# Latent normalisation statistics: per-quarter column sums and single-row broadcast matmuls in place of the per-token form, with the intermediates kept in the modulation row buffers

A Trainium2 kernel in raw Bass, reviewed for correctness before it was run.

## The reference

~~~python
import jax
import jax.numpy as jnp
from jax import lax
import numpy as np
D_MODEL = 1024
BATCH = 1
SEQ = 512
DEPTH = 2
GRID_W = 64
CTX_LEN = 256
N_MIXERS = 2
N_CONV_LAYERS = (DEPTH + 1) // 2
N_NA_LAYERS = DEPTH // 2
CONV_WIDTH = 31
NA_HEADS = 16
NA_HEAD_DIM = D_MODEL // NA_HEADS
NA_KH = 8
NA_KW = 16
NA_KB_W = 2 * NA_KW
NA_NCB = GRID_W // NA_KW
D_FF = ((8 * D_MODEL // 3 + 127) // 128) * 128
FFN_CONV_WIDTH = 3
N_MOD = 6
RMS_EPS = 1e-6
LN_EPS = 1e-5
NEG_INF = -1e30
kernel_name = 'hybrid_conv_natten_dit_block'
def rms_norm(x, g):
    xf = x.astype(jnp.float32)
    y = xf * lax.rsqrt(jnp.mean(xf * xf, axis=-1, keepdims=True) + RMS_EPS)
    return (y * g.astype(jnp.float32)).astype(x.dtype)
def layer_norm(x, g, b):
    xf = x.astype(jnp.float32)
    xc = xf - jnp.mean(xf, axis=-1, keepdims=True)
    y = xc * lax.rsqrt(jnp.mean(xc * xc, axis=-1, keepdims=True) + LN_EPS)
    return (y * g.astype(jnp.float32) + b.astype(jnp.float32)).astype(x.dtype)
def depthwise_conv(x, w):
    width = w.shape[0]
    pad = width // 2
    return lax.conv_general_dilated(
        x, w[:, None, :].astype(x.dtype), window_strides=(1,),
        padding=[(pad, width - 1 - pad)], dimension_numbers=('NWC', 'WIO', 'NWC'),
        feature_group_count=x.shape[-1])
def ada_mod(cond, w, b):
    m = jax.nn.silu(cond) @ w + b
    return jnp.split(m[..., None, :], N_MOD, axis=-1)
def modulate(h, shift, scale):
    return h * (1 + scale) + shift
def conformer_conv(h, w_pw1, b_pw1, w_dw, b_dw, ln_g, ln_b, w_pw2, b_pw2):
    u = h @ w_pw1 + b_pw1
    a, g = jnp.split(u, 2, axis=-1)
    u = a * jax.nn.sigmoid(g)
    u = depthwise_conv(u, w_dw) + b_dw
    u = jax.nn.silu(layer_norm(u, ln_g, ln_b))
    return u @ w_pw2 + b_pw2
def conv_ffn(h, w_up, w_dw, b_dw, w_down):
    u = h @ w_up
    gate, val = jnp.split(u, 2, axis=-1)
    gate = depthwise_conv(gate, w_dw) + b_dw
    return (jax.nn.gelu(gate) * val) @ w_down
def na_column_tables():
    qcol = np.arange(GRID_W).reshape(NA_NCB, NA_KW)
    kstart = np.clip(np.arange(NA_NCB) * NA_KW - NA_KW // 2, 0, GRID_W - NA_KB_W)
    kcol = kstart[:, None] + np.arange(NA_KB_W)[None, :]
    c0 = np.clip(qcol - NA_KW // 2, 0, GRID_W - NA_KW)
    kc = kcol[:, None, :]
    in_win = (kc >= c0[:, :, None]) & (kc < c0[:, :, None] + NA_KW)
    rel_idx = np.clip(kc - qcol[:, :, None] + NA_KW - 1, 0, 2 * NA_KW - 2)
    return kcol, in_win, rel_idx
def na_mixer(a_lat, a_ctx, w_qkv, w_o, rpb, with_ctx_queries):
    b, n, d = a_lat.shape
    rows = n // GRID_W
    kh = min(NA_KH, rows)
    scale = NA_HEAD_DIM ** -0.5
    qkv = (a_lat @ w_qkv).reshape(b, rows, GRID_W, 3, NA_HEADS, NA_HEAD_DIM)
    q_grid, k_grid, v_grid = qkv[..., 0, :, :], qkv[..., 1, :, :], qkv[..., 2, :, :]
    kv_c = (a_ctx @ w_qkv[:, d:]).reshape(b, a_ctx.shape[1], 2, NA_HEADS, NA_HEAD_DIM)
    k_c, v_c = kv_c[..., 0, :, :], kv_c[..., 1, :, :]
    kcol, in_win, rel_idx = na_column_tables()
    rpb_cols = jnp.where(jnp.asarray(in_win)[None, None],
                         rpb.astype(jnp.float32)[:, :, rel_idx], NEG_INF)
    n_loc = kh * NA_KB_W
    def attend_row(r):
        r0 = jnp.clip(r - kh // 2, 0, rows - kh)
        k_slab = lax.dynamic_slice_in_dim(k_grid, r0, kh, axis=1)[:, :, kcol]
        v_slab = lax.dynamic_slice_in_dim(v_grid, r0, kh, axis=1)[:, :, kcol]
        q_row = lax.dynamic_index_in_dim(q_grid, r, axis=1, keepdims=False).reshape(
            b, NA_NCB, NA_KW, NA_HEADS, NA_HEAD_DIM)
        row_rel = r0 + jnp.arange(kh) - r + (NA_KH - 1)
        bias = jnp.transpose(jnp.take(rpb_cols, row_rel, axis=1), (0, 2, 3, 1, 4))
        s_loc = jnp.einsum('bnqhd,bknjhd->bhnqkj', q_row, k_slab,
                           preferred_element_type=jnp.float32) * scale + bias
        s_ctx = jnp.einsum('bnqhd,bchd->bhnqc', q_row, k_c,
                           preferred_element_type=jnp.float32) * scale
        s = jnp.concatenate([s_loc.reshape(b, NA_HEADS, NA_NCB, NA_KW, n_loc), s_ctx], axis=-1)
        p = jax.nn.softmax(s, axis=-1).astype(v_grid.dtype)
        p_loc = p[..., :n_loc].reshape(b, NA_HEADS, NA_NCB, NA_KW, kh, NA_KB_W)
        o = (jnp.einsum('bhnqkj,bknjhd->bnqhd', p_loc, v_slab)
             + jnp.einsum('bhnqc,bchd->bnqhd', p[..., n_loc:], v_c))
        return o.reshape(b, GRID_W, d)
    o_lat = lax.map(attend_row, jnp.arange(rows))
    y_lat = jnp.moveaxis(o_lat, 0, 1).reshape(b, n, d) @ w_o
    y_ctx = None
    if with_ctx_queries:
        q_c = (a_ctx @ w_qkv[:, :d]).reshape(b, a_ctx.shape[1], NA_HEADS, NA_HEAD_DIM)
        s = jnp.einsum('bqhd,bkhd->bhqk', q_c, k_c, preferred_element_type=jnp.float32) * scale
        p = jax.nn.softmax(s, axis=-1).astype(v_c.dtype)
        y_ctx = jnp.einsum('bhqk,bkhd->bqhd', p, v_c).reshape(b, a_ctx.shape[1], d) @ w_o
    return y_lat, y_ctx
def setup_inputs(seed: int = 0) -> dict:
    key = jax.random.key(seed)
    ks = iter(jax.random.split(key, 32))
    D, F = D_MODEL, D_FF
    def nrm(shape, s):
        return jax.random.normal(next(ks), shape, jnp.float32) * s
    def gain(shape):
        return 1.0 + nrm(shape, 0.05)
    return {
        'x': nrm((BATCH, SEQ, D), 1.0),
        'c': nrm((BATCH, D), 1.0),
        'ctx': nrm((BATCH, CTX_LEN, D), 1.0),
        'c_ctx': nrm((D,), 1.0),
        'mod_w': nrm((DEPTH, D, N_MOD * D), 0.5 * D ** -0.5),
        'mod_b': nrm((DEPTH, N_MOD * D), 0.02),
        'mix_pre_g': gain((DEPTH, D)),
        'mix_post_g': gain((DEPTH, D)),
        'ffn_pre_g': gain((DEPTH, D)),
        'ffn_post_g': gain((DEPTH, D)),
        'cv_w_pw1': nrm((N_CONV_LAYERS, D, 2 * D), D ** -0.5),
        'cv_b_pw1': nrm((N_CONV_LAYERS, 2 * D), 0.02),
        'cv_w_dw': nrm((N_CONV_LAYERS, CONV_WIDTH, D), CONV_WIDTH ** -0.5),
        'cv_b_dw': nrm((N_CONV_LAYERS, D), 0.02),
        'cv_ln_g': gain((N_CONV_LAYERS, D)),
        'cv_ln_b': nrm((N_CONV_LAYERS, D), 0.02),
        'cv_w_pw2': nrm((N_CONV_LAYERS, D, D), D ** -0.5),
        'cv_b_pw2': nrm((N_CONV_LAYERS, D), 0.02),
        'na_w_qkv': nrm((N_NA_LAYERS, D, 3 * D), D ** -0.5),
        'na_w_o': nrm((N_NA_LAYERS, D, D), D ** -0.5),
        'na_rpb': nrm((N_NA_LAYERS, NA_HEADS, 2 * NA_KH - 1, 2 * NA_KW - 1), 0.5),
        'ffn_w_up': nrm((DEPTH, D, 2 * F), D ** -0.5),
        'ffn_w_dw': nrm((DEPTH, FFN_CONV_WIDTH, F), FFN_CONV_WIDTH ** -0.5),
        'ffn_b_dw': nrm((DEPTH, F), 0.02),
        'ffn_w_down': nrm((DEPTH, F, D), F ** -0.5),
    }
def reference(x, c, ctx, c_ctx, mod_w, mod_b, mix_pre_g, mix_post_g, ffn_pre_g, ffn_post_g,
              cv_w_pw1, cv_b_pw1, cv_w_dw, cv_b_dw, cv_ln_g, cv_ln_b, cv_w_pw2, cv_b_pw2,
              na_w_qkv, na_w_o, na_rpb, ffn_w_up, ffn_w_dw, ffn_b_dw, ffn_w_down):
    h_ctx = ctx
    for i in range(DEPTH):
        last = i == DEPTH - 1
        j = i // N_MIXERS
        use_na = (i % N_MIXERS) == 1
        sh1, sc1, g1, sh2, sc2, g2 = ada_mod(c, mod_w[i], mod_b[i])
        csh1, csc1, cg1, csh2, csc2, cg2 = ada_mod(c_ctx, mod_w[i], mod_b[i])
        a_lat = modulate(rms_norm(x, mix_pre_g[i]), sh1, sc1)
        need_ctx = use_na or not last
        a_ctx = modulate(rms_norm(h_ctx, mix_pre_g[i]), csh1, csc1) if need_ctx else None
        if use_na:
            y_lat, y_ctx = na_mixer(a_lat, a_ctx, na_w_qkv[j], na_w_o[j], na_rpb[j], not last)
        else:
            cv = (cv_w_pw1[j], cv_b_pw1[j], cv_w_dw[j], cv_b_dw[j],
                  cv_ln_g[j], cv_ln_b[j], cv_w_pw2[j], cv_b_pw2[j])
            y_lat = conformer_conv(a_lat, *cv)
            y_ctx = None if last else conformer_conv(a_ctx, *cv)
        x = x + g1 * rms_norm(y_lat, mix_post_g[i])
        ffn = (ffn_w_up[i], ffn_w_dw[i], ffn_b_dw[i], ffn_w_down[i])
        f_lat = conv_ffn(modulate(rms_norm(x, ffn_pre_g[i]), sh2, sc2), *ffn)
        x = x + g2 * rms_norm(f_lat, ffn_post_g[i])
        if not last:
            h_ctx = h_ctx + cg1 * rms_norm(y_ctx, mix_post_g[i])
            f_ctx = conv_ffn(modulate(rms_norm(h_ctx, ffn_pre_g[i]), csh2, csc2), *ffn)
            h_ctx = h_ctx + cg2 * rms_norm(f_ctx, ffn_post_g[i])
    return x
_drawn_inputs = setup_inputs
def setup_inputs(seed=0):
    import zlib
    import numpy as np
    out = dict(_drawn_inputs(seed))
    spreads = {}
    factors = {'mix_pre_g': 2.71,
     'mix_post_g': 2.726,
     'ffn_post_g': 2.815,
     'cv_b_pw1': 8.0,
     'cv_b_dw': 3.941,
     'cv_ln_g': 2.868,
     'cv_ln_b': 7.479,
     'cv_b_pw2': 4.441,
     'ffn_b_dw': 7.896}
    for name, (base, spread) in spreads.items():
        noise = np.random.default_rng([zlib.crc32(name.encode()), seed]).standard_normal(out[name].shape)
        drawn = base * np.exp(spread * noise) if base else spread * noise
        out[name] = jnp.asarray(drawn.astype(out[name].dtype))
    for name, factor in factors.items():
        out[name] = (out[name] * factor).astype(out[name].dtype)
    return out
~~~

## The kernel before

This version passed the check below.

Parts that the change does not touch are left out, as marked.

~~~python
from contextlib import ExitStack
import concourse.bass as bass
from concourse import mybir
F32 = mybir.dt.float32
F32R = mybir.dt.float32r
ALU = mybir.AluOpType
ACT = mybir.ActivationFunctionType
ds = bass.ds
P = 128
COMPACT = ("ffn_l", "att_l", "out_l")
POOL_CONV = 2
RING = 4
NEG_INF = -1e30
RMS_EPS = 1e-6
LN_EPS = 1e-5
GRID_W, NA_KH, NA_KW = 64, 8, 16
KB_W = 2 * NA_KW
LAT, CTX = "lat", "ctx"
def col_starts():
    return [min(max(n * NA_KW - NA_KW // 2, 0), GRID_W - KB_W) for n in range(GRID_W // NA_KW)]
class Phase:
    def __init__(self, name, kind, side, iters, kts, src, ring=RING, lo="pool", acc_evacs=0, width=P):
# ... lines 23 to 48 left out
def build(nc, x, ctx, mod_w, cv_w_pw1, cv_w_pw2, na_w_qkv, na_w_o, ffn_w_up, ffn_w_down, na_rpb,
          vectors, ident_in, mask_in, out):
    L, D = x.shape
    C = ctx.shape[0]
    N = {LAT: L, CTX: C}
    KD = D // P
    F = ffn_w_down.shape[1]
    KF = F // P
    MOD = 6 * KD
    TAPS = vectors["cv_w_dw"].shape[0] // KD
    PADC = TAPS // 2
    HEAD_D = 64
    NB = GRID_W // NA_KW
    SCALE = HEAD_D ** -0.5
    RPB_ROWS, RPB_COLS = na_rpb.shape[2], na_rpb.shape[3]
    RPB_HEAD = RPB_ROWS * RPB_COLS
    HEADS = na_rpb.shape[1]
    RUN = (NA_KH - 1) * RPB_COLS + NA_KW + KB_W
    STARTS = col_starts()
    WIN = NA_KH * KB_W
    OFFS = [STARTS[n] - NA_KW * n for n in range(NB)]
    at, rows = {}, 0
    for name, ap in vectors.items():
        at[name] = rows
        rows += ap.shape[0]
    VT = (rows + P - 1) // P
    def w_cols(w, r0, kt, c, width=P):
        return w[r0:r0 + kt * P, ds(c, width)].rearrange("(k p) n -> p k n", p=P)
    CHUNK = 4 * P
    DOWN_K = [8, 7, 7]
    DOWN_R = [0, 8, 15]
    phases = {}
    def phase(name, kind, side, iters, kts, src, **kw):
        phases[name] = Phase(name, kind, side, iters, kts, src, **kw)
    def add_ada(name, layer, m0, tiles):
        phase(name, "ada", None, tiles // 8, [KD // 4] * 8,
# ... lines 85 to 115 left out
    add_up("up1", LAT, 1)
    add_down("down1", LAT, 1)
    INIT_EVACS = VT + 2 * KD
    order = list(phases.values())
    lay_out_counts(order, INIT_EVACS)
    following = {a.name: b for a, b in zip(order, order[1:])}
    stack = ExitStack()
    with stack:
        def sb(name, cols, dt=F32, on=stack):
            return on.enter_context(nc.sbuf_tensor(name, [P, cols], dt))
        def sem(name):
            return stack.enter_context(nc.semaphore(name))
        X = {LAT: sb("x_lat", KD * L), CTX: sb("x_ctx", KD * C)}
        raw = [sb(f"w_raw{i}", KD * P) for i in range(RING)]
        whi = [sb(f"w_hi{i}", KD * P, F32R) for i in range(RING)]
        wlo = [sb(f"w_lo{i}", KD * P, F32R) for i in range(RING)]
        vec = sb("vectors", VT * P)
        mod = sb("modulation", 2 * 2 * MOD)
        drv = sb("derived", 2 * 2 * 4 * KD)
        ident = sb("ident", P)
        ones = sb("ones", P)
        cond = sb("cond", 2 * KD)
        acc = {LAT: sb("feature_sum_lat", L), CTX: sb("feature_sum_ctx", C)}
        rowmax = [sb(f"row_max{i}", 1) for i in range(2)]
        negmax = [sb(f"neg_max{i}", 1) for i in range(2)]
        rowsum = [sb(f"row_sum{i}", 1) for i in range(2)]
        spacer, negmax_credit = sb("spacer", 1), sb("credit", 1)
        root_t, inv_t = sb("root_by_token", L // P), sb("inverse_by_token", L // P)
        pool_spacer, act_spacer = sb("pool_spacer", 1), sb("act_spacer", 1)
        rowinv = [sb(f"row_inv{i}", 1) for i in range(2)]
        with ExitStack() as g:
            gate_in = [sb(f"gate_in{i}", L + 2, on=g) for i in range(1)]
            gate = [sb(f"gate{i}", L, on=g) for i in range(1)]
        with ExitStack() as g:
            sq = [sb(f"sq{i}", L, on=g) for i in range(2)]
        with ExitStack() as g:
            probs1, probsT1 = sb("probs1", 512, on=g), sb("probs_t1", 512, on=g)
        ada_row = [sb(f"ada_row{i}", P) for i in range(2)]
        keep = sb("scratch_room", 2 * L + 8)
        Hhi, Hlo, Yh, SQ = {}, {}, {}, {}
        for side in (LAT, CTX):
            with ExitStack() as g:
                Hhi[side] = sb(f"h_hi_{side}", KD * N[side], F32R, on=g)
                Hlo[side] = sb(f"h_lo_{side}", KD * N[side], F32R, on=g)
            with ExitStack() as g:
                Yh[side] = sb(f"y_{side}", KD * N[side], on=g)
                SQ[side] = sb(f"squares_{side}", KD * N[side], on=g)
            sb(f"h_room_{side}", 2 * KD * N[side])
        with ExitStack() as g:
            tok = sb("x_by_token", (L + C) // P * D, on=g)
            vec_rows = sb("vector_rows", VT * P, on=g)
            rpb_rows = sb("rpb_rows", RPB_HEAD, on=g)
            rpb_back = sb("rpb_backwards", RPB_HEAD, on=g)
        UW = {s: N[s] + 2 * PADC for s in N}
        with ExitStack() as g:
            U, V, Yb, Ghi, Glo = {}, {}, {}, {}, {}
            with ExitStack() as h:
                U[LAT] = sb("u_lat", KD * UW[LAT], on=h)
            with ExitStack() as h:
                Yb[LAT] = sb("yb_lat", KD * L, on=h)
            sb("u_room", KD * UW[LAT], on=g)
            V[LAT] = sb("v_lat", KD * L, on=g)
            with ExitStack() as h:
                U[CTX] = sb("u_ctx", KD * UW[CTX], on=h)
                V[CTX] = sb("v_ctx", KD * C, on=h)
                glu_a = [sb(f"glu_a{i}", L, on=h) for i in range(2)]
# ... lines 182 to 206 left out
        bank = [stack.enter_context(nc.psum_tensor(f"bank{i}", [P, 512], F32)) for i in range(8)]
        STAT, RINV = bank[4], bank[6]
        FIRST = [bank[i] for i in (2, 3, 4, 6)]
        SCORES = [[bank[5], bank[6]], [bank[0], bank[1]]]
        TURNED = [bank[7], bank[2]]
        V_TURNED = bank[3]
        ADA_T = [bank[5], bank[7]]
        table_dram = nc.dram_tensor("padded_rpb", (NA_KW + na_rpb.shape[1] * RPB_HEAD + NA_KW,), F32,
                                    kind="Internal").ap()
        w_in = [sem(f"w_in{i}") for i in range(RING)]
        w_hi = sem("w_hi")
# ... lines 218 to 231 left out
        mods = sem("mods")
        stat = sem("stat")
        rms = sem("rms")
        spread = sem("spread")
# ... lines 236 to 268 left out
        def vcol(name, i):
            return vec[:, ds(at[name] + i, 1)]
        def window(ap, n, r0, r1):
            return ap.rearrange("p (r c) -> p r c", c=GRID_W)[:, r0:r1, STARTS[n]:STARTS[n] + KB_W]
        def mod_cols(side, layer, part):
# ... lines 274 to 337 left out
        FFN_CUTS = (1, 5, 6, 10)
        block = stack.enter_context(nc.Block())
        @block.sync
        def _(sp):
            def load(ph, it, j, first):
                s = ph.slot(j)
                if first and j < ph.ring:
# ... lines 345 to 352 left out
                sp.dma_start(raw[s][:, 0:kt * ph.width].rearrange("p (k n) -> p k n", n=ph.width),
                             ph.src(it, j)).then_inc(w_in[s], 16)
            def tables(it, j, first):
                if not (first and j == 0):
                    sp.wait_ge(bias_rdy, it * 4 + 2 * j)
# ... lines 358 to 362 left out
                for hp in range(2):
                    src = bass.AP(tensor=table_dram.tensor, offset=it * (4 * RPB_HEAD) + (2 * j + hp) * RPB_HEAD,
                                  ap=[[RPB_COLS, P // NA_KW], [1, NA_KW], [1, RUN]])
                    sp.dma_start(table[0][:, hp * RUN:(hp + 1) * RUN], src).then_inc(tab_in, 16)
            for ph in order:
                def body(it, first):
                    for j in range(ph.per):
                        load(ph, it, j, first)
# ... lines 371 to 385 left out
        def _(pool):
            pool.memset(ones[:, :], 1.0).then_inc(ones_s, 1)
            for t in ada_row:
                pool.memset(t[:, :], 0.0).then_inc(row_z, 1)
            pool.memset(acc[CTX][:, 0:NA_KW], 0.0).then_inc(zeros_s, 1)
            def lo_of(ph, it, j):
                s, kt = ph.slot(j), ph.kts[j]
# ... lines 393 to 406 left out
            def lo_first(ph, prev):
                n = min(prev.ring, ph.ring) if prev.split and prev.lo == ph.lo else 0
                for j in range(n, ph.ring):
                    lo_of(ph, 0, j)
            def add_up(side, base, tile, src, waits):
                waits()
                pool.wait_ge(summed, tile + (base + 1))
                pool.tensor_tensor(acc[side][:, :], acc[side][:, :], src, ALU.add).then_inc(summed, 1)
            pool.wait_ge(evac, INIT_EVACS)
            pool.wait_ge(rpb_out, 16)
# ... lines 417 to 454 left out
            def conv_sums(side, name, c0):
                base = sum0[name]
                pool.memset(acc[side][:, :], 0.0).then_inc(summed, 1)
                by_dve = KD if side == CTX else KD - POOL_CONV
                with pool.Fori(0, by_dve) as m:
# ... lines 460 to 464 left out
            def y_phase(name, prev, stat_read):
                ph = phases[name]
                side, n, base = ph.side, N[ph.side], sum0[name]
                pool.wait_ge(stat, stat_read)
                pool.memset(acc[side][:, :], 0.0).then_inc(summed, 1)
                if ph.lo == "pool":
                    lo_first(ph, phases[prev])
# ... lines 472 to 501 left out
            def head_bias(m, hp):
                if hp == 0:
                    pool.wait_ge(tab_in, m * 32 + 32)
                for n in range(NB):
                    run = table[0][:, hp * RUN:(hp + 1) * RUN]
                    rel = bass.AP(tensor=run.tensor, offset=run.offset + RUN - 1 - NA_KW - OFFS[n],
                                  ap=[list(run.ap[0]), [-RPB_COLS, NA_KH], [-1, KB_W]])
                    mk = mask[:, n * KB_W:(n + 1) * KB_W]
                    mk = bass.AP(tensor=mk.tensor, offset=mk.offset, ap=[list(mk.ap[0]), [0, NA_KH], [1, KB_W]])
                    ins = pool.tensor_tensor(
                        bias[hp][:, n * 512:n * 512 + 256].rearrange("p (k j) -> p k j", j=KB_W),
# ... lines 513 to 522 left out
            def qkv_body(it, last):
                for j in range(ph.per):
                    lo_ahead(ph, it, j, last)
                    mj = j // 3
                    if j % 3 == 2 and not (isinstance(it, int) and it == 0 and mj == 0):
                        for hp in range(2):
                            pool.wait_ge(s_max, it * 16 + (8 * mj - 8 + 7 + hp + 2))
# ... lines 530 to 535 left out
        def _(act):
            act.dma_start(ident[:, :], ident_in).then_inc(cst_in, 16)
            loads = 0
            for name, ap in vectors.items():
                r, n = at[name], ap.shape[0]
                done = 0
                while done < n:
                    p = (r + done) % P
                    k = min(n - done, P - p)
                    t = (r + done) // P
                    act.dma_start(vec_rows[p:p + k, t * P:(t + 1) * P], ap[done:done + k, :]).then_inc(v_in, 16)
                    done += k
                    loads += 1
# ... lines 549 to 554 left out
            for start in (0, NA_KW + rpb_size):
                act.dma_start(table_dram[start:start + NA_KW].rearrange("(a n) -> a n", a=1),
                              acc[CTX][0:1, 0:NA_KW]).then_inc(pad_in, 16)
            act.dma_start(rpb_rows[0:HEADS, :], na_rpb[0].rearrange("h a b -> h (a b)")).then_inc(rpb_in, 16)
            def hi_of(ph, it, j, first):
                s, kt = ph.slot(j), ph.kts[j]
                act.wait_ge(w_in[s], it * (16 * ph.per // ph.ring) + (ph.landed0[s] + 16 * (j // ph.ring + 1)))
                if first and j < ph.ring:
                    if ph.reader0[s]:
                        act.wait_ge(blk, ph.reader0[s])
                else:
                    act.wait_ge(blk, it * ph.per + (ph.blk0 + j - ph.ring + 1))
                act.activation(whi[s][:, 0:kt * P], raw[s][:, 0:kt * P], ACT.Copy).then_inc(w_hi, 1)
            def hi_ahead(ph, it, j, last):
                nj, nit, nph = j + ph.ring, it, ph
                if nj >= ph.per:
                    nj -= ph.per
                    if last:
                        nph, nit = following.get(ph.name), 0
                        if nph is None or not nph.split or nj >= nph.ring:
                            return
                        hi_of(nph, 0, nj, True)
                        return
                    nit = it + 1
                hi_of(nph, nit, nj, False)
            def hi_first(ph, prev):
                n = min(prev.ring, ph.ring) if prev.split else 0
                for j in range(n, ph.ring):
                    hi_of(ph, 0, j, True)
            def root(ch, stage, eps):
                act.wait_ge(stat, ch.stat0 + stage)
                w = ch.n // P if ch.compact else ch.n
                act.activation((root_t if ch.compact else RINV)[:, 0:w], STAT[:, 0:w], ACT.Sqrt, bias=eps,
                               scale=1.0 / D).then_inc(rms, 1)
            def square_of(ch, t, j):
                tile = ds(t * (2 * ch.n) + j * ch.n, ch.n)
                act.activation(SQ[ch.side][:, tile], X[ch.side][:, tile], ACT.Square).then_inc(x_sq, 1)
            def square_updated(ch, t, j):
                act.wait_ge(x_up, t * 2 + (ch.up0 + j + 1))
                square_of(ch, t, j)
            def hi_h(ch, t, j):
                act.wait_ge(t_rdy, t * 2 + (ch.h0 + j + 1))
                tile = ds(t * (2 * ch.n) + j * ch.n, ch.n)
                act.activation(Hhi[ch.side][:, tile], SQ[ch.side][:, tile],
                               ACT.Identity, bias=mod[:, ds(t * 2 + (ch.pre[1] + j), 1)]).then_inc(h_hi, 1)
            evs = 0
            for t in range(VT):
                act.wait_ge(turned, evs + 1)
                act.activation(vec[:, t * P:(t + 1) * P], FIRST[evs % 4][:, 0:P], ACT.Copy).then_inc(evac, 1)
                evs += 1
            act.wait_ge(evac, VT)
            act.activation(cond[:, :], vec[:, at["c"]:at["c"] + 2 * KD], ACT.Silu).then_inc(cond_s, 1)
            def read_inputs():
                nonlocal evs
                for side in (CTX, LAT):
                    for k in range(KD):
                        act.wait_ge(turned, evs + 1)
                        act.activation(X[side][:, k * N[side]:(k + 1) * N[side]], FIRST[evs % 4][:, 0:N[side]],
                                       ACT.Copy).then_inc(evac, 1)
# ... lines 614 to 641 left out
            def ada_phase(name, layer, m0, cuts=(), hooks=None):
# ... lines 643 to 645 left out
                def body(it, last):
                    for u in range(2):
                        act.wait_ge(blk, it * 8 + (ph.blk0 + 4 * u + 4))
                        for g in range(4):
                            r = slice(32 * g, 32 * g + 2)
                            ins = act.activation(ada_row[u][r, :], bank[u][r, 0:P], ACT.Copy)
                        ins.then_inc(row_out, 1)
                        act.wait_ge(ada_tr, it * 2 + (c0 + u + 1))
# ... lines 654 to 660 left out
            def ln_square(ch, t, j):
                i = 0 if ch.side == CTX else 1
                act.wait_ge(centred, t * 2 + (i * KD + j + 1))
                tile = ds(t * (2 * ch.n) + j * ch.n, ch.n)
                act.activation(SQ[ch.side][:, tile], V[ch.side][:, tile], ACT.Square).then_inc(x_sq, 1)
            def ln_silu(ch, t, j):
                act.wait_ge(t_rdy, t * 2 + (ch.h0 + j + 1))
# ... lines 668 to 792 left out
            def pt_copy(m, t):
# ... lines 794 to 796 left out
                act.activation(probsT[t % 2][:, :], TURNED[t % 2][:, :], ACT.Copy).then_inc(pt_ev, 1)
            def by_rows(ap):
                return ap.rearrange("p (n r c) -> p r n c", n=NB, c=NA_KW)
            def o_tile(t, m):
                return t[:, ds(m * L, L)].rearrange("p (r n c) -> p r n c", n=NB, c=NA_KW)
            def attend(m, ahead):
# ... lines 803 to 810 left out
                act.activation(o_tile(Ohi, m), by_rows(bank[4][:, :]), ACT.Copy).then_inc(o_hi, 1)
            act.activation(negmax_credit[:, :], ident[:, 0:1], ACT.Copy).then_inc(pt_ev, 1)
            take_pair(0, 0, False)
            with act.Fori(0, ph.iters - 2) as it:
                attend(it * 2, lambda: take_pair(it, 1, False))
                attend(it * 2 + 1, lambda: take_pair(it + 1, 0, False))
            for it in (ph.iters - 2, ph.iters - 1):
                last = it == ph.iters - 1
                attend(it * 2, lambda: take_pair(it, 1, last))
                attend(it * 2 + 1, lambda: None if last else take_pair(it + 1, 0, True))
            y_phase("o", "qkv")
            post_now(al)
# ... lines 823 to 832 left out
        def _(dve):
            def lo_of(ph, it, j):
                s, kt = ph.slot(j), ph.kts[j]
                dve.wait_ge(w_hi, it * ph.per + (ph.spl0 + j + 1))
                dve.tensor_tensor(wlo[s][:, 0:kt * P], raw[s][:, 0:kt * P],
                                  whi[s][:, 0:kt * P].bitcast(F32), ALU.subtract).then_inc(w_lo, 1)
            dve.memset(negmax[0][:, :], 0.0).then_inc(gate_cv, 1)
            dve.memset(negmax[1][:, :], 0.0).then_inc(g_rdy, 1)
            dve.memset(rowmax[0][:, :], 0.0).then_inc(prod, 1)
            dve.memset(rowmax[1][:, :], 0.0).then_inc(prod, 1)
            dve.memset(rowinv[0][:, :], 0.0).then_inc(s_max, 1)
            dve.memset(spacer[:, :], 0.0).then_inc(s_max, 1)
            dve.memset(rowinv[1][:, :], 0.0).then_inc(o_lo, 1)
            def gains(side, layer, kinds):
                for kind in kinds:
                    part = {0: 1, 1: 2, 2: 4, 3: 5}[kind]
                    g = {0: "mix_pre_g", 1: "mix_post_g", 2: "ffn_pre_g", 3: "ffn_post_g"}[kind]
                    c0 = mod_cols(side, layer, part)
                    d0 = drv_col0(side, layer, kind)
                    v0 = at[g] + layer * KD
                    dve.scalar_tensor_tensor(drv[:, d0:d0 + KD], mod[:, c0:c0 + KD],
                                             1.0 if kind in (0, 2) else 0.0, vec[:, v0:v0 + KD],
                                             ALU.add, ALU.mult).then_inc(mods, 1)
            dve.wait_ge(rpb_in, 16)
            dve.tensor_copy(rpb_back[0:HEADS, :], rpb_rows[0:HEADS, ::-1]).then_inc(rpb_rev, 1)
            dve.wait_ge(evac, VT)
            def recip(ch, stage):
                dve.wait_ge(rms, ch.rms0 + stage)
                if ch.compact:
                    dve.reciprocal(inv_t[:, 0:ch.n // P], root_t[:, 0:ch.n // P]).then_inc(rcp, 1)
                    dve.wait_ge(spread, ch.spread0 + stage)
                else:
                    dve.reciprocal(RINV[:, 0:ch.n], RINV[:, 0:ch.n]).then_inc(rcp, 1)
                    dve.wait_ge(rcp, ch.rms0 + stage)
            def update_pair(ch, t):
                n, s = ch.n, ch.side
                for j in range(2):
                    y = ch.Y[:, ds(t * (2 * n) + j * n, n)]
                    dve.scalar_tensor_tensor(y, y, drv[:, ds(t * 2 + (ch.gain + j), 1)], RINV[:, 0:n],
                                             ALU.mult, ALU.mult).then_inc(y_sc, 1)
                for j in range(2):
                    xk = X[s][:, ds(t * (2 * n) + j * n, n)]
                    dve.wait_ge(y_sc, t * 2 + (ch.up0 + j + 1))
                    dve.tensor_tensor(xk, xk, ch.Y[:, ds(t * (2 * n) + j * n, n)], ALU.add).then_inc(x_up, 1)
            def add_squares_pair(ch, t):
                n, sq_ = ch.n, SQ[ch.side]
                dve.wait_ge(x_sq, t * 2 + (ch.sq0 + 2))
                even = sq_[:, ds(t * (2 * n), n)]
                dve.tensor_tensor(even, even, sq_[:, ds(t * (2 * n) + n, n)], ALU.add).then_inc(sq_pair, 1)
            def scale_pair(ch, t):
                n, s = ch.n, ch.side
                for j in range(2):
                    tile = ds(t * (2 * n) + j * n, n)
                    dve.scalar_tensor_tensor(SQ[s][:, tile], X[s][:, tile],
                                             drv[:, ds(t * 2 + (ch.pre[0] + j), 1)], RINV[:, 0:n],
                                             ALU.mult, ALU.mult).then_inc(t_rdy, 1)
            def lo_pair(ch, t):
                n, s = ch.n, ch.side
                for j in range(2):
                    tile = ds(t * (2 * n) + j * n, n)
                    dve.wait_ge(h_hi, t * 2 + (ch.h0 + j + 1))
                    dve.scalar_tensor_tensor(Hlo[s][:, tile], SQ[s][:, tile],
                                             mod[:, ds(t * 2 + (ch.pre[1] + j), 1)],
                                             Hhi[s][:, tile].bitcast(F32),
# ... lines 897 to 900 left out
            def ln_centre_pair(ch, t):
                n, s = ch.n, ch.side
                for j in range(2):
                    v = V[s][:, ds(t * (2 * n) + j * n, n)]
                    dve.scalar_tensor_tensor(v, STAT[:, 0:n], -1.0 / D, v, ALU.mult, ALU.add).then_inc(centred, 1)
            def ln_scale_pair(ch, t):
                n, s = ch.n, ch.side
                for j in range(2):
                    v = V[s][:, ds(t * (2 * n) + j * n, n)]
                    dve.scalar_tensor_tensor(v, v, vcol("cv_ln_g", t * 2 + j), RINV[:, 0:n],
                                             ALU.mult, ALU.mult).then_inc(t_rdy, 1)
            def ln_lo_pair(ch, t):
# ... lines 913 to 958 left out
            def ln_first(ch, i):
                dve.wait_ge(stat, ch.stat0 + 1)
                dve.wait_ge(conv, KD + 2 if i == 0 else 2 * KD - POOL_CONV)
            convolve(CTX, 0, KD // 2)
# ... lines 963 to 1042 left out
            def normalise(i, t):
                par = t % 2
                dve.wait_ge(p_exp, i[0] * 8 + (t + 1))
                dve.reciprocal(rowinv[par][:, :], rowsum[par][:, :]).then_inc(p_inv, 1)
                dve.wait_ge(p_inv, i[0] * 8 + (t + 1))
                dve.tensor_scalar(probs[par][:, :], probs[par][:, :], rowinv[par][:, :], None,
                                  ALU.mult).then_inc(p_nrm, 1)
            def attend(m, q, more=True):
                i = (m,)
                take_max(i, 0)
# ... lines 1053 to 1077 left out
        def _(pe):
# ... lines 1079 to 1086 left out
            for t in range(VT):
                b = own_bank()
                r = min(P, rows - t * P)
                pe.transpose(b[:, 0:r], vec_rows[0:r, t * P:(t + 1) * P], ident[0:r, 0:r]).then_inc(turned, 1)
                evs += 1
            def turn_inputs():
                nonlocal evs
                for side, s, t0 in ((CTX, c_in, L // P), (LAT, x_in, 0)):
                    pe.wait_ge(s, 16)
                    for k in range(KD):
                        b = own_bank()
                        for t in range(N[side] // P):
                            ins = pe.transpose(b[:, t * P:(t + 1) * P],
                                               tok[:, (t0 + t) * D + k * P:(t0 + t) * D + (k + 1) * P],
                                               ident[:, :])
                        ins.then_inc(turned, 1)
                        evs += 1
                pe.wait_ge(evac, INIT_EVACS)
                stat_squares(chains["in_c"])
            def ada_phase(name, layer, m0, cuts=(), hooks=None):
# ... lines 1107 to 1110 left out
                def body(it, last):
                    for u in range(2):
# ... lines 1113 to 1123 left out
                        pe.wait_ge(row_out, it * 2 + (c0 + u + 1))
                        pe.transpose(ADA_T[u][:, 0:P], ada_row[u][:, :], ident[:, :]).then_inc(ada_tr, 1)
                loop(pe, ph, body, cuts, hooks)
            def products(b, n, s, kts, hi, lo, k0, first, last, ready=None):
                for k in range(kts):
                    if ready:
                        pe.wait_ge(ready[0], ready[1] + k0 + k + 1)
                    w = slice(k * P, (k + 1) * P)
                    a = slice((k0 + k) * n, (k0 + k + 1) * n)
                    pe.matmul(b, whi[s][:, w], hi[:, a], start=(first and k == 0), stop=False)
                    pe.matmul(b, whi[s][:, w], lo[:, a], start=False, stop=False)
                    ins = pe.matmul(b, wlo[s][:, w], hi[:, a], start=False, stop=(last and k == kts - 1))
                return ins
            def split_wait(ph, it, j):
                pe.wait_ge(w_lo, it * ph.per + (ph.spl0 + j + 1))
            def linear(name, ready, cuts=(), hooks=None):
# ... lines 1140 to 1142 left out
                def body(it, last):
                    for j in range(4):
                        split_wait(ph, it, j)
                        if ph.kind == "up" and j % 2 == 0:
                            pe.wait_ge(evac, it * 2 + (ph.evac0 + j // 2 - 1))
                        elif ph.kind == "up":
                            pe.wait_ge(prod, it * 2 + (2 + up_pairs0[name] + j // 2 - 1))
                        else:
                            pe.wait_ge(evac, it * 4 + (ph.evac0 + j - 3))
                            if name == "pw2l" and j % 2 == 1:
                                pe.wait_ge(prod, 2 + KF - 1 + j // 2)
                        at_first = isinstance(it, int) and (it, j) == (0, 0)
                        products(bank[j][:, 0:n], n, ph.slot(j), KD, hi, lo, 0, True, True,
                                 ready if at_first else None).then_inc(blk, 1)
                loop(pe, ph, body, (1, *cuts), hooks)
            def down(name, pairs0, steps=None):
                ph = phases[name]
                n = N[ph.side]
                pe.wait_ge(evac, ph.evac0)
                def body(it, last):
                    for j in range(ph.per):
                        t, part = j // 3, j % 3
                        split_wait(ph, it, j)
                        if part == 0:
                            pe.wait_ge(evac, it * 4 + (ph.evac0 + t - 3))
                        products(bank[t][:, 0:n], n, ph.slot(j), DOWN_K[part], Ghi[ph.side], Glo[ph.side],
                                 DOWN_R[part], part == 0, part == 2,
                                 (g_rdy, 1 + pairs0) if (it, t) == (0, 0) else None).then_inc(blk, 1)
                        for step in (steps or {}).get((it, j), ()):
                            step()
                loop(pe, ph, body)
            def by_token(ch, src, col0, first, last):
                for j in range(ch.n // P):
                    ins = pe.matmul(STAT[:, j:j + 1], src[:, col0 + j * P:col0 + (j + 1) * P], ones[:, 0:1],
                                    start=(first and j == 0), stop=(last and j == ch.n // P - 1))
                return ins
            def spread_inverse(ch, stage):
                pe.wait_ge(rcp, ch.rms0 + stage)
                for j in range(ch.n // P):
                    col = inv_t[:, j:j + 1]
                    col = bass.AP(tensor=col.tensor, offset=col.offset, ap=[list(col.ap[0]), [0, P]])
                    ins = pe.matmul(RINV[:, j * P:(j + 1) * P], col, ident[:, :], start=True, stop=True)
                ins.then_inc(spread, 1)
            def stat_sum(ch, name):
                pe.wait_ge(summed, sum0[name] + KD + 1)
                if ch.compact:
                    by_token(ch, acc[ch.side], 0, True, True).then_inc(stat, 1)
                    spread_inverse(ch, 1)
                    return
                pe.matmul(STAT[:, 0:ch.n], ones[:, :], acc[ch.side][:, :], start=True, stop=True).then_inc(stat, 1)
            def stat_squares(ch):
                step = 1 if ch.pair0 is None else 2
                for k in range(0, KD, step):
                    if step == 1:
                        pe.wait_ge(x_sq, ch.sq0 + k + 1)
                    else:
                        pe.wait_ge(sq_pair, ch.pair0 + k // 2 + 1)
                    if ch.compact:
                        ins = by_token(ch, SQ[ch.side], k * ch.n, k == 0, k == KD - 1)
                        continue
                    ins = pe.matmul(STAT[:, 0:ch.n], ones[:, :], SQ[ch.side][:, k * ch.n:(k + 1) * ch.n],
                                    start=(k == 0), stop=(k == KD - step))
                ins.then_inc(stat, 1)
                if ch.compact:
                    spread_inverse(ch, 2)
            pe.wait_ge(cond_s, 1)
            def normed(name):
                return h_lo, chains[name].h0
            mc, ll, ml, fc, fl, al = (chains[k] for k in ("mix_c", "ln_l", "mix_l", "ffn_c", "ffn_l", "att_l"))
            pe.wait_ge(ones_s, 1)
            ada_phase("ada0a", 0, 0, hooks={1: turn_inputs})
            pe.wait_ge(rms, 1)
            stat_squares(chains["in_l"])
            linear("pw1c", normed("in_c"))
            linear("pw1l", normed("in_l"))
            lc = chains["ln_c"]
            def ln_c_stats():
                stat_sum(lc, "conv_c")
                pe.wait_ge(centred, KD)
                stat_squares(lc)
            ada_phase("ada0b", 0, 2 * KD, (2,), {2: ln_c_stats})
            linear("pw2c", normed("ln_c"))
            stat_sum(mc, "pw2c")
            ada_phase("ada1", 1, 0, (2,), {2: lambda: stat_squares(mc)})
            def ln_l_squares():
                pe.wait_ge(centred, 2 * KD)
# ... lines 1229 to 1238 left out
            pe.wait_ge(evac, ph.evac0)
            def qkv_products(it, mj, first=False):
                ready = normed("ffn_l") if first else None
                def ev(k):
                    if not first:
                        pe.wait_ge(kv_ev, it * 10 + (5 * mj - 5 + k))
                b0, n1, n2 = bank, L, C
                s = [ph.slot(3 * mj + j) for j in range(3)]
                if first:
                    for j in (1, 2):
                        split_wait(ph, it, j)
                        products(b0[2][:, (j - 1) * n2:j * n2], n2, s[j], KD, Hhi[CTX], Hlo[CTX], 0, True, True)
                split_wait(ph, it, 3 * mj)
                ev(1)
                products(b0[0][:, 0:n1], n1, s[0], KD, Hhi[LAT], Hlo[LAT], 0, True, True,
                         ready).then_inc(blk, 1)
                split_wait(ph, it, 3 * mj + 1)
                ev(5)
                ins = products(b0[1][:, 0:n1], n1, s[1], KD, Hhi[LAT], Hlo[LAT], 0, True, True)
                if not first:
                    ins = products(b0[2][:, 0:n2], n2, s[1], KD, Hhi[CTX], Hlo[CTX], 0, True, True)
                ins.then_inc(blk, 1)
                split_wait(ph, it, 3 * mj + 2)
                if not first:
                    pe.wait_ge(vt_ev, it * 6 + 3 * mj)
                ins = products(b0[3][:, 0:n1], n1, s[2], KD, Hhi[LAT], Hlo[LAT], 0, True, True)
                if not first:
                    pe.wait_ge(kv_ev, it * 10 + (5 * mj + 2))
                    ins = products(b0[2][:, n2:2 * n2], n2, s[2], KD, Hhi[CTX], Hlo[CTX], 0, True, True)
                ins.then_inc(blk, 1)
            def turn_v(m, q, b):
# ... lines 1270 to 1273 left out
                for i in range(4 if b < 2 else 2):
                    ins = pe.transpose(V_TURNED[:, i * P:(i + 1) * P],
                                       vT[q][:, (4 * b + i) * P:(4 * b + i + 1) * P], ident[:, :])
                ins.then_inc(vt_tr, 1)
            def score(m, q, n, products_ahead=True):
                if n < 2:
                    pe.wait_ge(s_max, m * 8 + 2)
                if n == 1 and products_ahead:
                    pe.wait_ge(kv_ev, m * 5 + 8)
                for part in range(2):
# ... lines 1284 to 1330 left out
            qkv_products(0, 0, first=True)
            pe.transpose(bank[7][:, 0:P], ident[:, :], ident[:, :]).then_inc(pt_tr, 1)
            pe.matmul(bank[4][0:HEAD_D, 0:2], ident[:, 0:HEAD_D], ident[:, 0:2], start=True, stop=True).then_inc(pv, 1)
            for b in range(3):
                turn_v(0, 0, b)
# ... lines 1336 to 1359 left out
VECTORS = ["mod_b", "mix_pre_g", "mix_post_g", "ffn_pre_g", "ffn_post_g", "cv_b_pw1", "cv_b_dw", "cv_ln_g",
           "cv_ln_b", "cv_b_pw2", "cv_w_dw", "ffn_b_dw", "ffn_w_dw", "c", "c_ctx"]
MATRICES = ["mod_w", "cv_w_pw1", "cv_w_pw2", "na_w_qkv", "na_w_o", "ffn_w_up", "ffn_w_down", "na_rpb"]
def kernel(**inputs):
# ... lines 1364 to 1368 left out
    def give(name, a):
        arrays[f"in_{name}"] = a
        return nc.dram_tensor(f"in_{name}", a.shape, F32, kind="ExternalInput").ap()
# ... lines 1372 to 1387 left out
    out = nc.dram_tensor("out", tuple(x.shape), F32, kind="ExternalOutput").ap()
# ... lines 1389 to 1392 left out
~~~

## The change

For the three exposed latent chains (`ffn_l`, `att_l`, `out_l`), the feature sum is produced as four 32-partition groups, one per quarter of the 512 tokens, instead of one token per partition. `by_quarter` uses 32 columns of `ones` as the stationary operand, so activations only stream as the moving operand. The root and reciprocal then run on a `[128, 128]` tile. `spread_inverse` broadcasts one row of each group to all partitions with four one-row matmuls, and the root and its inverse live in the two `ada_row` buffers, which the modulation phases have finished with.

~~~diff
--- before.py
+++ after.py
@@ -139,9 +139,8 @@
         rowmax = [sb(f"row_max{i}", 1) for i in range(2)]
         negmax = [sb(f"neg_max{i}", 1) for i in range(2)]
         rowsum = [sb(f"row_sum{i}", 1) for i in range(2)]
         spacer, negmax_credit = sb("spacer", 1), sb("credit", 1)
-        root_t, inv_t = sb("root_by_token", L // P), sb("inverse_by_token", L // P)
         pool_spacer, act_spacer = sb("pool_spacer", 1), sb("act_spacer", 1)
         rowinv = [sb(f"row_inv{i}", 1) for i in range(2)]
         with ExitStack() as g:
             gate_in = [sb(f"gate_in{i}", L + 2, on=g) for i in range(1)]
@@ -150,8 +149,9 @@
             sq = [sb(f"sq{i}", L, on=g) for i in range(2)]
         with ExitStack() as g:
             probs1, probsT1 = sb("probs1", 512, on=g), sb("probs_t1", 512, on=g)
         ada_row = [sb(f"ada_row{i}", P) for i in range(2)]
+        root_t, inv_t = ada_row
         keep = sb("scratch_room", 2 * L + 8)
         Hhi, Hlo, Yh, SQ = {}, {}, {}, {}
         for side in (LAT, CTX):
             with ExitStack() as g:
@@ -582,9 +582,9 @@
                 for j in range(n, ph.ring):
                     hi_of(ph, 0, j, True)
             def root(ch, stage, eps):
                 act.wait_ge(stat, ch.stat0 + stage)
-                w = ch.n // P if ch.compact else ch.n
+                w = P if ch.compact else ch.n
                 act.activation((root_t if ch.compact else RINV)[:, 0:w], STAT[:, 0:w], ACT.Sqrt, bias=eps,
                                scale=1.0 / D).then_inc(rms, 1)
             def square_of(ch, t, j):
                 tile = ds(t * (2 * ch.n) + j * ch.n, ch.n)
@@ -858,9 +858,9 @@
             dve.wait_ge(evac, VT)
             def recip(ch, stage):
                 dve.wait_ge(rms, ch.rms0 + stage)
                 if ch.compact:
-                    dve.reciprocal(inv_t[:, 0:ch.n // P], root_t[:, 0:ch.n // P]).then_inc(rcp, 1)
+                    dve.reciprocal(inv_t[:, :], root_t[:, :]).then_inc(rcp, 1)
                     dve.wait_ge(spread, ch.spread0 + stage)
                 else:
                     dve.reciprocal(RINV[:, 0:ch.n], RINV[:, 0:ch.n]).then_inc(rcp, 1)
                     dve.wait_ge(rcp, ch.rms0 + stage)
@@ -1170,24 +1170,24 @@
                                  (g_rdy, 1 + pairs0) if (it, t) == (0, 0) else None).then_inc(blk, 1)
                         for step in (steps or {}).get((it, j), ()):
                             step()
                 loop(pe, ph, body)
-            def by_token(ch, src, col0, first, last):
-                for j in range(ch.n // P):
-                    ins = pe.matmul(STAT[:, j:j + 1], src[:, col0 + j * P:col0 + (j + 1) * P], ones[:, 0:1],
-                                    start=(first and j == 0), stop=(last and j == ch.n // P - 1))
+            def by_quarter(src, col0, first, last):
+                for g in range(4):
+                    ins = pe.matmul(STAT[32 * g:32 * (g + 1), 0:P], ones[:, 0:32],
+                                    src[:, col0 + g * P:col0 + (g + 1) * P], start=first, stop=last)
                 return ins
             def spread_inverse(ch, stage):
                 pe.wait_ge(rcp, ch.rms0 + stage)
-                for j in range(ch.n // P):
-                    col = inv_t[:, j:j + 1]
-                    col = bass.AP(tensor=col.tensor, offset=col.offset, ap=[list(col.ap[0]), [0, P]])
-                    ins = pe.matmul(RINV[:, j * P:(j + 1) * P], col, ident[:, :], start=True, stop=True)
+                for g in range(4):
+                    row = slice(32 * g, 32 * g + 1)
+                    ins = pe.matmul(RINV[:, g * P:(g + 1) * P], ones[row, :], inv_t[row, :],
+                                    start=True, stop=True)
                 ins.then_inc(spread, 1)
             def stat_sum(ch, name):
                 pe.wait_ge(summed, sum0[name] + KD + 1)
                 if ch.compact:
-                    by_token(ch, acc[ch.side], 0, True, True).then_inc(stat, 1)
+                    by_quarter(acc[ch.side], 0, True, True).then_inc(stat, 1)
                     spread_inverse(ch, 1)
                     return
                 pe.matmul(STAT[:, 0:ch.n], ones[:, :], acc[ch.side][:, :], start=True, stop=True).then_inc(stat, 1)
             def stat_squares(ch):
@@ -1197,9 +1197,9 @@
                         pe.wait_ge(x_sq, ch.sq0 + k + 1)
                     else:
                         pe.wait_ge(sq_pair, ch.pair0 + k // 2 + 1)
                     if ch.compact:
-                        ins = by_token(ch, SQ[ch.side], k * ch.n, k == 0, k == KD - 1)
+                        ins = by_quarter(SQ[ch.side], k * ch.n, k == 0, k == KD - 1)
                         continue
                     ins = pe.matmul(STAT[:, 0:ch.n], ones[:, :], SQ[ch.side][:, k * ch.n:(k + 1) * ch.n],
                                     start=(k == 0), stop=(k == KD - step))
                 ins.then_inc(stat, 1)
~~~

## The check

The check is the build for the chip, then a run in the instruction-level simulator with its race detector on. The run must end, and the outputs must be finite and agree with the reference within bounds. The ways it can end:

A. it passes
B. a data race: two accesses to the same memory (SBUF, PSUM or DRAM) that nothing orders, a PSUM bank conflict among them
C. a semaphore race: a wait that different increments can meet, or an increment or clear that is not ordered with a wait and can change what the wait sees
D. deadlock or hang: instructions wait on each other for ever, whether the build finds the cycle, the simulator stops, or the run times out
E. NaN or inf turns up in an output or on the way
F. wrong values: finite, but they differ from the reference by more than the check allows
G. a read of memory that was never written or still holds another tile's data, or an access out of bounds
H. the build refuses the kernel: no space, an operand or instruction that the hardware rules do not allow, or a check of the builder such as low-precision accumulation
I. the chip stops the program with an error

## The review, before the run

**Layout and arithmetic.** All compact chains are latent, so n = 512 = 4·128 and the four groups cover every token. `by_quarter` puts the sums of tokens 128g..128g+127 in all 32 partitions of group g, columns 0..127. `root` reads `STAT[:, 0:P]`, which is fully written, so no unwritten PSUM is read. `inv_t[32g, c]` is the inverse for token 128g+c. `ones[row, :]` against `inv_t[row, :]` puts it in `RINV[:, g*P + c]` on all partitions. The 1/D scale and eps are unchanged, and everything stays fp32.

**PSUM flags.** Each group issues `start=first` at k = 0. The Trainium skill's PSUM page says a starting matmul clears the written bits of its bank only in the 32-partition quadrants it writes. The four groups therefore do not clear each other, and k = 1..7 accumulate. The `ada` phase already fills rows `32 * g` of one bank, and `ACT.Copy` reads them back.

**Counts.** `stat`, `rms`, `rcp` and `spread` still rise once per stage. `then_inc` sits on the last of the four matmuls, as before. No wait value changed, so no new deadlock or semaphore race is visible.

**Stage to stage.** ACT's second write of `root_t` waits on `stat`. PE raises that only after `spread_inverse(ch, 1)`, which waited on `rcp`, so the DVE read is finished. DVE's second write of `inv_t` follows `rms`, which follows the PE read. Safe.

**`ada_row` against its own phases.** ACT waits `ada_tr` for every u before moving on, and the last modulation phase, `ada1`, precedes the first compact chain. The old rows have been read before `root` writes. Safe.

**`ada_row` against the scratch.** This place deserves the least trust. `gate_in`/`gate`, `sq` and `probs1`/`probsT1` are each allocated and released before `ada_row`, so `ada_row` starts at the same address. `ada_row[0]` covers columns 0..127 and `ada_row[1]` columns 128..255 of `gate_in[0]`, `sq[0]` and `probs1`. The old `root_t` and `inv_t` were outside that region.
- `sq`: `stat_sum` waits `summed` up to `sum0[name] + KD + 1`, so Pool has read all squares before ACT writes `root_t`. Safe.
- `probs1` after `ffn_l`: the exponentials need scores that PE issues after the second spread. Safe.
- `gate_in` body in `up1`: it is evacuated after PE products that follow the `att_l` spread. Safe.
- `gate_in` edge columns: `L + 2` implies zero columns at 0 and 513, and `sq` overwrites both, so they must be cleared again before `up1`. Column 0 is now `root_t` column 0. If ACT or DVE clears it after the `att_l` chain, it is ordered. If Pool clears it straight after its last `o` add, nothing shown orders that with `root`, which would be a race and a corrupted edge. The clearing lines are not shown, so this stays open.

**Row tiles.** `spread_inverse` issues four matmuls from row groups 0, 32, 64 and 96 into the same bank and quadrants. The Trainium skill's PSUM page reports that TensorE writes from different row tiles into one bank and quadrant can collide. The old version used all 128 rows. A simulator that treats PE as one in-order stream accepts this; one that models row-tile overlap would flag it.

**Build.** Operands start at partitions 0, 32, 64 and 96, which the Trainium skill's TensorE page lists as legal tile positions. Partition 96 as a matmul input start has no visible precedent here, so a small refusal risk remains. Space only shrinks.

**Numerics.** `root_t` is positive because of eps, so the reciprocal is finite in all 128×128 elements.

Every visible dependency closes. What remains is the unseen edge clearing and the row-tile overlap.

Chances: A 0.46, B 0.33, C 0.01, D 0.02, E 0.02, F 0.06, G 0.01, H 0.09, I 0.00.

Forecast: A

## The result

The version failed with a data race.

~~~text
PsumBankConflict: PSUM bank conflict (core 0): PE WRITE(bank6) and the earlier PE WRITE(bank6) both use PSUM bank 6, partitions 0-31, and nothing orders them: the earlier instruction is PE instruction #5216 and engine PE is only synchronized with PE instructions through #5215. PSUM collision: two Tensor Engine matmuls from different row tiles (stationary operands at SBUF partitions 0 and 32, tiling mode 32x128) write the same PSUM bank quadrant (partitions 0-127 and 0-127) without ordering. The PE array runs different row tiles of one tiling mode concurrently; on trn2 this is NRT error 1004 (PSUM_COLLISION) at 4 or more fp32 columns per matmul and silently wrong sums at 1-2 columns. Order the two with a semaphore wait, or put them on different banks. (neuron-cc's scheduler fences such pairs, in a pass concourse does not run; Tile serializes the accesses to each PSUM bank.)
Prior Instruction I-12629 :  PE Matmult wait:S[rcp]>=11 out=[dt.float32@bank6_set:[[512, 128], [1, 128]]] in=[dt.float32@ada_row1_set:[[128, 1], [1, 128]], dt.float32@ones_set:[[128, 1], [1, 128]]] start_tensor_calc=True stop_tensor_calc=True tile_size=(32, 128) tile_position=(0, 0) 
Current Instruction I-12630 :  PE Matmult out=[dt.float32@bank6_set+128:[[512, 128], [1, 128]]] in=[dt.float32@ada_row1_set+4096:[[128, 1], [1, 128]], dt.float32@ones_set+4096:[[128, 1], [1, 128]]] start_tensor_calc=True stop_tensor_calc=True tile_size=(32, 128) tile_position=(32, 0) 
~~~

## The repair

A later version passed the same check. Against the failing version:

~~~diff
--- before.py
+++ after.py
@@ -1173,21 +1173,21 @@
                 loop(pe, ph, body)
             def by_quarter(src, col0, first, last):
                 for g in range(4):
                     ins = pe.matmul(STAT[32 * g:32 * (g + 1), 0:P], ones[:, 0:32],
                                     src[:, col0 + g * P:col0 + (g + 1) * P], start=first, stop=last)
                 return ins
             def spread_inverse(ch, stage):
                 pe.wait_ge(rcp, ch.rms0 + stage)
                 for g in range(4):
-                    row = slice(32 * g, 32 * g + 1)
-                    ins = pe.matmul(RINV[:, g * P:(g + 1) * P], ones[row, :], inv_t[row, :],
-                                    start=True, stop=True)
+                    pick = ident[:, 32 * g:32 * g + 1]
+                    pick = bass.AP(tensor=pick.tensor, offset=pick.offset, ap=[list(pick.ap[0]), [0, P]])
+                    ins = pe.matmul(RINV[:, g * P:(g + 1) * P], pick, inv_t[:, :], start=True, stop=True)
                 ins.then_inc(spread, 1)
             def stat_sum(ch, name):
                 pe.wait_ge(summed, sum0[name] + KD + 1)
                 if ch.compact:
                     by_quarter(acc[ch.side], 0, True, True).then_inc(stat, 1)
                     spread_inverse(ch, 1)
                     return
                 pe.matmul(STAT[:, 0:ch.n], ones[:, :], acc[ch.side][:, :], start=True, stop=True).then_inc(stat, 1)
             def stat_squares(ch):
~~~

## Why

**The fault.** `spread_inverse` was rewritten to broadcast one row per group:

`row = slice(32 * g, 32 * g + 1)`
`ins = pe.matmul(RINV[:, g * P:(g + 1) * P], ones[row, :], inv_t[row, :], start=True, stop=True)`

Both operands have one partition, starting at 0, 32, 64 and 96 for g = 0..3. A one-row contraction occupies only a 32-row strip of the PE array, so the four matmuls land in four row tiles. The message shows this for the first two: `tile_size=(32, 128) tile_position=(0, 0)`, then `tile_position=(32, 0)`.

All four outputs go to `RINV`, which is `bank[6]`. The slices differ in columns, but each covers all 128 partitions, so all four quadrants of one bank are shared.

Between the four there is no wait. `pe.wait_ge(rcp, ch.rms0 + stage)` stands before the loop, and the only increment is on the last matmul.

**How the message arises.** The prior instruction carries `wait:S[rcp]>=11` and writes `bank6_set` at offset 0 from `ada_row1_set` at offset 0. That is g = 0.

The current one writes `bank6_set+128`, which is `g * P` for g = 1. It reads `ada_row1_set+4096`, which is 32 rows of 128 elements, so partition 32.

The checker counts different row tiles of one tiling mode as concurrent. Program order on PE therefore does not order this pair, and the shared bank and quadrants make it a conflict. Disjoint columns do not help, because the conflict is per bank and quadrant.

**The contrast.** The version before also wrote four column ranges of the same bank with no wait between them, and it passed. Its stationary operand was a broadcast column of `inv_t` over all 128 partitions, so every matmul used the full array height and there was only one row tile.

`by_quarter` also issues four matmuls into one bank. They contract over all 128 partitions and write `STAT[32 * g:32 * (g + 1), 0:P]`, which are different column tiles in different quadrants. Those run before the spread in each compact stage and were not reported.

**The repair.** The stationary operand becomes column 32g of `ident`, repeated 128 times with step 0, and the moving operand becomes the whole of `inv_t`. The result in column c is the sum over p of `ident[p, 32g]` times `inv_t[p, c]`, which is `inv_t[32g, c]` on every output partition. The values are the same.

The contraction now spans 128 rows, so there are no separate row tiles left to overlap. This is a cure, not a silencing: the condition for the collision is gone. It needs every row of `inv_t` to be finite, because rows multiplied by zero now enter the sum. The four groups of `by_quarter` fill all 128 partitions, and `recip` writes `inv_t[:, :]`.

**Not involved.** The failing version's `root_t, inv_t = ada_row`, the wider `root` and `recip`, and `by_quarter` all stand unchanged in the repaired version, which passed. Reuse of the `ada_row` buffers is therefore not at fault, and neither is the overlap in address with the `gate_in` columns that the review inferred from the allocation order.

**Not settled.** The message names one pair, g = 0 and g = 1. Nothing is shown for the pairs with g = 2 and g = 3, though they have the same shape. Which chain and stage `rcp` 11 belongs to depends on lines left out. Semaphore waits between the four matmuls, which the message suggests, were not run.

## On a chip

Harm is to be expected: the Trainium skill's PSUM page ("PSUM — Partial Sum Buffer") reports that TensorE writes from different row tiles of one tiling mode into one bank and quadrant raise the collision error, status 1004, from 4 fp32 columns per matmul upward. These matmuls write 128 columns each. This rests on that page and on the tool message, which says the same; no chip run of this kernel is shown.

## The review in hindsight

The review named the cause but chose another letter. Its "Row tiles" paragraph identified four matmuls from row groups 0, 32, 64 and 96 into the same bank and quadrants, and noted that the old version used all 128 rows.

The step that went wrong is "A simulator that treats PE as one in-order stream accepts this; one that models row-tile overlap would flag it." That turned a stated hardware rule into an open question about the tool, and the forecast leaned on the permissive reading. The PSUM page it cited says that software must order such writes, and gives 4 fp32 columns as the threshold for the error. `RINV[:, g * P:(g + 1) * P]` is 128 columns wide, and no `wait_ge` stands inside the loop. No line closed the suspicion, so "Every visible dependency closes" did not follow.

It also placed the least trust in the `ada_row` overlap with `gate_in`. The repaired version keeps that allocation order and passed.

The quadrant argument for `by_quarter`, the unchanged counts and the stage-to-stage ordering were right.

## What to carry to other kernels

When a matmul is narrowed to fewer contraction rows, work out its row tile from the operands' start partition and row count, and list every matmul in a different row tile that writes the same PSUM bank and quadrant and that no semaphore orders with it. Issue order on TensorE does not order those writes when they are of one tiling mode, and disjoint columns do not separate them. Use different banks, put a wait between them on a semaphore that the earlier matmul itself increments, or keep the full 128-row contraction with a selector column, as the repair here does; with a selector, check that the rows multiplied by zero are written and finite. Where the output partitions are narrowed instead and the contraction keeps all 128 rows, as in `by_quarter`, there is only one row tile, so this collision does not arise; the PSUM page also lets different column tiles write disjoint partitions of one bank at the same time.
